# A change to a kernel

A Trainium2 kernel in raw Bass. Each change is traced through the code before it is run; then its result is given, and at the end why.

## The inputs

From the reference program:

~~~python
D_MODEL = 1024
BATCH = 1
SEQ = 256
DEPTH = 2
DEC_BATCH = 8
DEC_SEQ = 4
PAST_LEN = 2048
PAGE_SIZE = 128
N_META = 16
CONV_WIDTH = 31
D_CONV = D_MODEL
N_HEADS = D_MODEL // 64
QK_NOPE = 64
QK_ROPE = 32
V_HEAD = 64
KV_LORA = 4 * QK_NOPE
Q_LORA = D_MODEL // 2
ROPE_BASE = 10000.0
Q_BLOCK = 128
D_FF = 2816
N_EXPERTS = 8
TOP_K = 2
D_EXPERT = 7 * D_MODEL // 2
N_CONV_LAYERS = (DEPTH + 1) // 2
N_ATTN_LAYERS = DEPTH // 2
N_DENSE_LAYERS = (DEPTH + 1) // 2
N_MOE_LAYERS = DEPTH // 2
ALPHA = (2.0 * DEPTH) ** 0.25
BETA = (8.0 * DEPTH) ** -0.25
SM_SCALE = (QK_NOPE + QK_ROPE) ** -0.5
LN_EPS = 1e-5
RMS_EPS = 1e-6
kernel_name = 'conformer_mla_hybrid_decode_step'
~~~

The reference program's inputs, by name, type and shape:

~~~text
x_prompt: float32 [1, 256, 1024]
x_sample: float32 [8, 4, 1024]
state_conv: float32 [1, 8, 30, 1024]
cache_ckv: float32 [1, 160, 128, 256]
cache_krope: float32 [1, 160, 128, 32]
page_table: int32 [8, 16]
meta_tokens: float32 [16, 1024]
conv_w_in: float32 [1, 1024, 2048]
conv_b_in: float32 [1, 2048]
conv_w_dw: float32 [1, 31, 1024]
conv_b_dw: float32 [1, 1024]
conv_ln_g: float32 [1, 1024]
conv_ln_b: float32 [1, 1024]
conv_w_out: float32 [1, 1024, 1024]
mla_w_in: float32 [1, 1024, 800]
mla_g_q: float32 [1, 512]
mla_g_kv: float32 [1, 256]
mla_w_uq: float32 [1, 512, 16, 96]
mla_w_uk: float32 [1, 256, 16, 64]
mla_w_uv: float32 [1, 256, 16, 64]
mla_w_out: float32 [1, 16, 64, 1024]
ffn_w_gu: float32 [1, 1024, 5632]
ffn_w_down: float32 [1, 2816, 1024]
moe_w_router: float32 [1, 1024, 8]
moe_w_gu: float32 [1, 8, 1024, 7168]
moe_w_down: float32 [1, 8, 3584, 1024]
ln_g: float32 [2, 2, 1024]
ln_b: float32 [2, 2, 1024]
~~~

## The kernel

This version passes the check below. Parts that the changes do not touch are left out, as marked.

~~~python
from contextlib import ExitStack
import numpy as np
import concourse.bass as bass
from concourse import mybir
F32 = mybir.dt.float32
F32R = mybir.dt.float32r
I32 = mybir.dt.int32
ALU = mybir.AluOpType
ACT = mybir.ActivationFunctionType
AX = mybir.AxisListType.X
P = 128
D = 1024
DC = D // P
SEQ, N_META, DEC_B, DEC_T = 256, 16, 8, 4
# ... lines 15 to 18 left out
PAGES = PAST // PAGE
TAPS = 31
HIST = TAPS - 1
HEADS, NOPE, ROPE, VH = 16, 64, 32, 64
# ... lines 23 to 26 left out
NEXP, DEXP = 8, 3584
# ... lines 28 to 34 left out
TAIL = T - TAIL0
# ... lines 36 to 38 left out
SLOTS = P
MAX_JOBS = 12
WIDE = 1024
STEPS = -(-DEXP // WIDE)
HALVES = [min(WIDE, DEXP - WIDE * s) // 512 for s in range(STEPS)]
JOB_UNITS = 6 * sum(HALVES)
RAW, SPLIT = 6, 3
UNIT = 2048
AHEAD = 2
# ... lines 48 to 52 left out
U_MOUT = U_UQ + 4
U_MOE = U_MOUT + 4
# ... lines 55 to 61 left out
    def add(kind, s):
        first[kind, s] = len(order)
        order.extend((kind, s, part) for part in range(2 * HALVES[s]))
# ... lines 65 to 79 left out
NEXT_AFTER = last_unit("up", STEPS - 1)
HALF = SLOTS // 2
FIRST_JOBS = 3
# ... lines 83 to 89 stand in the diff
        for key in pattern:
            if left.get(key):
                seq.append(left[key].pop(0))
        assert not any(left.values())
    for h in range(2 * STEPS - 1):
        stages = {"g": ("gate", "H", h), "u": ("up", "H", h)}
        if h:
            stages["y"] = ("down",) + small[h - 1]
        add("gygyuyuy", stages)
        seq.append(("turn", "H", h, 0))
# ... lines 100 to 135 stand in the diff
assert VEC_ROWS <= P
def rope_tables():
    half = ROPE // 2
# ... lines 139 to 144 left out
def build(nc, x_prompt, x_sample, state_conv, cache_ckv, cache_krope, page_table, meta_tokens,
# ... lines 146 to 153 left out
    def place(name, off, shape, dt=F32):
        size = int(np.prod(shape[1:])) * 4
        assert base + off + size <= limit, (name, off, size)
        return nc.alloc_sbuf_tensor_at(name, shape, dt, offset=base + off)
    def sem(name):
        return ctx.enter_context(nc.semaphore(name))
    class Region:
        def __init__(self, start, end):
            self.at, self.end = start, end
        def __call__(self, name, shape, dt=F32):
            t = place(name, self.at, shape, dt)
            self.at += int(np.prod(shape[1:])) * 4
            self.at = -(-self.at // 32) * 32
            assert self.at <= self.end, (name, self.at, self.end)
            return t
    KB = 1024
    ACTV = T * DC * 4
# ... lines 171 to 177 stand in the diff
    x_lo = place("x_lo", A0 + 2 * ACTV, [P, DC, T], F32R)
    work = place("work", A0 + 3 * ACTV, [P, DC, T])
    sq = place("sq", A0 + 4 * ACTV, [P, DC, T])
    Z0 = A0 + 5 * ACTV
    LIM = limit - base
    cst = Region(Z0, LIM)
    ident = cst("ident", [P, P])
    ones = cst("ones", [P, P])
    before = cst("before", [P, P])
# ... lines 187 to 195 left out
    Z = cst.at
# ... lines 197 to 201 left out
    gate = cv("gate", [P, 2, T])
# ... lines 203 to 277 left out
    mo = Region(Z, LIM)
    xt = mo("xt", [P, 3, D])
# ... lines 280 to 304 left out
    jobi = mo("jobi", [P, MAX_JOBS + 2], I32)
    slot_i = mo("slot_i", [P, 2, 2, 3], I32)
    xt_hi = place("xt_hi", mo.at, [P, 3, D], F32R)
# ... lines 308 to 318 stand in the diff
    sg = me("sg", [P, WIDE])
    picks = place("picks", me.at, [P, 3, PLACES], F32R)
    hh = me("hh", [P, WIDE])
    xrow = me("xrow", [P, D])
    y_row = me("y_row", [P, D])
# ... lines 324 to 337 stand in the diff
    last_t = place("last_t", A0 + 5632, [P, 3, SLOTS])
    comb = place("comb", A0 + 7168, [P, 3 * P])
    zrow = place("zrow", A0 + 4 * ACTV + 1024, [P, D])
    y_tok = [xt[:, 0], xt[:, 1], xt[:, 2], half_p[:], sg_p[:], hh_p[:]]
    rows_in = nc.dram_tensor("rows_in", [(MAX_JOBS + 1) * SLOTS, D], F32, kind="Internal").ap()
    rows_out = nc.dram_tensor("rows_out", [(MAX_JOBS + 1) * SLOTS, D], F32, kind="Internal").ap()
    ps = ctx.enter_context(nc.psum_tensor("ps", [P, 8, 512], F32))
# ... lines 345 to 357 left out
    hist_copied = sem("hist_copied")
    x_ld = sem("x_ld")
# ... lines 360 to 365 stand in the diff
    group_free = sem("group_free")
    gate_ready = sem("gate_ready")
# ... lines 368 to 417 left out
    rt_act = sem("rt_act")
    rt_const = sem("rt_const")
# ... lines 420 to 428 stand in the diff
    y_st = sem("y_st")
    slots_ready = sem("slots_ready")
    rows_lo = sem("rows_lo")
    rows_sent = sem("rows_sent")
    rows_ld = sem("rows_ld")
# ... lines 434 to 456 left out
    def block_unit(u, w, kc0, nk, c0, n=256):
# ... lines 458 to 489 left out
    def moe_slot_base(s):
        return 32 * len([u for u in range(U_MOE) if u % RAW == s])
# ... lines 492 to 498 stand in the diff
        if u == ROPE_U:
            o = out[:, 0:UNIT].rearrange("p (c a r b n) -> p c a r b n", c=8, a=2, r=4, b=2)
# ... lines 501 to 523 left out
    def tail_values(to, i):
        a, q = divmod(i, 2)
        rows = slice(VH * a, VH * a + VH)
# ... lines 527 to 529 left out
    def turned(s):
        if s < STEPS - 1:
# ... lines 532 to 560 stand in the diff
        return c + 4 if c < 3 else 2 * c + 2
    def windows(m):
        a = u_s[:, m]
        return bass.AP(tensor=a.tensor, offset=a.offset, ap=[a.ap[0], [HIST + DEC_T, DEC_B], [1, DEC_T], [1, TAPS]])
    def tap_row(m):
        return w_dw[:, m].unsqueeze(1).unsqueeze(1).broadcast_to([P, DEC_B, DEC_T, TAPS])
    def page_of(engine, s, p):
        at = slice(s * PAGES + p, s * PAGES + p + 1) if isinstance(s, int) else bass.ds(s * PAGES + p, 1)
        return engine.value_load(pages[0:1, at], min_val=0, max_val=cache_ckv.shape[1] - 1)
    @block.sync
    def _(sp):
        xt = [(xtok[0:N_META, 0], meta_tokens), (xtok[N_META:P, 0], x_prompt[0, 0:P - N_META]),
# ... lines 573 to 575 left out
        for o, i in xt:
            sp.dma_start(o, i).then_inc(x_ld, 16)
        def load(u):
            if u >= RAW:
                sp.wait_ge(lo_done, u - RAW + 1)
            for o, i in unit_loads(u):
                sp.dma_start(o, i).then_inc(raw_ready[u % RAW], 16)
        load(0)
        load(1)
        half = HIST * 4
        for b in range(2):
            sp.dma_start(hist[0:half, b], state_conv[0, 4 * b:4 * b + 4].rearrange("s t d -> (s t) d")).then_inc(hist_ld, 16)
# ... lines 588 to 617 left out
        sp.wait_ge(p_vc, PAIRS + 1)
        fetch(numbers, 1)
        with sp.Fori(1, DEC_B // 2) as it:
            for b in range(2):
                numbers = page_numbers(it * 2 + b)
                sp.wait_ge(s_pv, it * 2 + (b - 1))
                fetch(numbers, b)
        def gate_src(e):
            v = e_gu[bass.ds(e, 1)].rearrange("e p c n -> p (e c) n")
            def src(kind, s, part, half=False):
                n, nk = (512, 4) if half else (512 * HALVES[s], 4 // HALVES[s])
                c0 = (512 if half else WIDE) * s + (DEXP if kind == "up" else 0)
# ... lines 630 to 637 left out
        def fetch_unit(to, src, ready):
            sp.dma_start(to.rearrange("p (c n) -> p c n", n=512 if src.shape[-1] == 512 else WIDE), src).then_inc(ready, 16)
        sp.wait_ge(ranked, 1)
        gates, downs = {}, {}
        for i, x in enumerate("HAB"):
# ... lines 643 to 668 stand in the diff
        sp.dma_start(y_prompt[0, P - N_META:2 * P - N_META], acc[:, 1]).then_inc(stores, 16)
        sp.wait_ge(fin_out, 3)
        sp.dma_start(y_prompt[0, 2 * P - N_META:SEQ], acc[0:QT, 2]).then_inc(stores, 16)
        sp.dma_start(y_sample.rearrange("b t d -> (b t) d"), acc[QT:TAIL, 2]).then_inc(stores, 16)
    @block.gpsimd
    def _(pool):
        nc.gpsimd.memset(ident[:], 1.0).then_inc(consts_made, 1)
# ... lines 676 to 686 left out
        pool.wait_ge(unit_used, U_MIN)
# ... lines 688 to 734 left out
        pool.wait_ge(slots_ready, 1)
        for b, (t0, n) in enumerate(TB):
# ... lines 737 to 758 stand in the diff
                pool.indirect_dma_start(out=y_tok[2 * b + o][0:n], out_offset=None, in_=rows_out,
                                        in_offset=bass.IndirectOffsetOnAxis(ap=slot_i[0:n, 1, o, b:b + 1], axis=0)
                                        ).then_inc(y_back, 16)
    @block.scalar
    def _(act):
# ... lines 764 to 776 left out
        def split(u, it=None, late=False):
# ... lines 778 to 780 left out
            act.wait_ge(raw_ready[u % RAW], raw_target(u) + (0 if it is None else it * 32))
            if u >= SPLIT:
                act.wait_ge(unit_used, extra + (u - SPLIT + 1))
# ... lines 784 to 795 left out
        def clear_rows(i):
            if i == 0:
                act.wait_ge(zrow_made, 1)
            to = [rows_in[SLOTS * b:SLOTS * b + SLOTS] for b in range(MAX_JOBS + 1)]
# ... lines 800 to 922 left out
        for q, bank in enumerate(WUK_BANKS):
            last = nc.scalar.activation(wukT[:, 2 * q:2 * q + 2], ps[:, bank, :].rearrange("p (j r) -> p j r", j=2), ACT.Copy)
        last.then_inc(mla_act, 1)
        for q, bank in enumerate(K_BANKS):
# ... lines 927 to 982 left out
        for i in range(4):
            at, of = tail_values(x_hi, i)
# ... lines 985 to 994 left out
        for i in range(6):
# ... lines 996 to 999 left out
            nc.scalar.activation(xt[0:n, b, 512 * hf:512 * hf + 512], ps[0:n, ROW_BANKS[i], :], ACT.Copy).then_inc(rt_act, 1)
        act.wait_ge(rt_dve, 1)
        nc.scalar.activation(tk[:, 3], tk[:, 2], ACT.Exp).then_inc(rt_act, 1)
        def y_out(j):
            act.wait_ge(unit_used, j * JOB_UNITS + (FIRST_JOBS * JOB_UNITS + U_MOE))
            act.wait_ge(y_st, j * 16 + ZERO_STORES * 16)
            nc.scalar.activation(y_row[:], ps[:, 4:6, :].rearrange("p b n -> p (b n)"), ACT.Copy).then_inc(m_yc, 1)
            act.wait_ge(m_yc, j + 1)
            act.dma_start(rows_out[bass.ds(j * SLOTS + 5 * HALF, SLOTS)], y_row[:]).then_inc(y_st, 16)
        def rows_upper(n, bank):
            act.wait_ge(m_g, n)
            nc.scalar.activation(g_hi[:], ps[:, bank:bank + 2, :].rearrange("p b (c s) -> p (b c) s", s=SLOTS), ACT.Copy).then_inc(m_gh, 1)
        def split_moe(k, j):
            u = U_MOE + k
            act.wait_ge(raw_ready[u % RAW], moe_raw_target(RAW + k, j))
# ... lines 1015 to 1077 stand in the diff
                    split_moe(k + AHEAD, j)
                if k == 1:
                    y_out(j)
                if last and k == last_unit("gate", STEPS - 1) + 2:
                    nc.scalar.activation(lastw[:, 11, 0:1], eps[:, 0:1], ACT.Sqrt)
                if k - 1 in SILU_AFTER:
                    s = SILU_AFTER[k - 1]
                    act.wait_ge(unit_used, j * JOB_UNITS + (FIRST_JOBS * JOB_UNITS + U_MOE + k))
                    nc.scalar.activation(sg[:, 0:512 * HALVES[s]], ps[:, 0:HALVES[s], :].rearrange("p b n -> p (b n)"), ACT.Silu
                                         ).then_inc(m_sg, 1)
                if k - 1 in TURN_AFTER:
                    s = TURN_AFTER[k - 1]
                    act.wait_ge(m_hT, j * STEPS + (s + 1))
                    to, of = turned(s)
                    nc.scalar.activation(hT_hi[:, to], of, ACT.Copy).then_inc(m_hTc, 1)
                if k - 1 == NEXT_AFTER and not last:
                    rows_upper(j + 2, 6)
                if k - 1 == NEXT_AFTER and last:
                    act.wait_ge(last_pe, 1)
                    nc.scalar.activation(comb[:], ps[:, 6, 0:3 * P], ACT.Copy).then_inc(last_act, 1)
# ... lines 1098 to 1116 left out
    def _(v):
        V = nc.vector
# ... lines 1119 to 1548 left out
        key, rank_e, heavy, light, sign, over, more, plain, dyn, first_row, limit_, shift = [ex[:, i] for i in range(12)]
        square, by_first, tokens = [P, NEXP, NEXP], [P, FIRST_JOBS, NEXP], [P, 3, NEXP]
        chain(V.scalar_tensor_tensor(out=key, in0=counts, scalar=float(NEXP), in1=eidx[:], op0=ALU.mult, op1=ALU.subtract))
# ... lines 1552 to 1559 left out
        mark(V.scalar_tensor_tensor(out=over, in0=sign, scalar=-float(HALF), in1=counts, op0=ALU.mult, op1=ALU.add))
# ... lines 1561 to 1563 left out
        mark(V.scalar_tensor_tensor(out=first_row, in0=rank_e, scalar=-float(NEXP - 2), in1=light, op0=ALU.add, op1=ALU.mult))
        chain(V.tensor_scalar(limit_, sign, float(HALF), float(SLOTS), ALU.mult, ALU.add))
        mark(V.scalar_tensor_tensor(out=jobs[:], in0=over, scalar=float(SLOTS), in1=more, op0=ALU.is_gt, op1=ALU.add))
        mark(V.scalar_tensor_tensor(out=first_row, in0=heavy, scalar=2.0, in1=first_row, op0=ALU.mult, op1=ALU.add))
        chain(V.scalar_tensor_tensor(out=key, in0=plain, scalar=float(4 * T), in1=limit_, op0=ALU.mult, op1=ALU.add))
# ... lines 1569 to 1576 left out
        chain(V.scalar_tensor_tensor(out=first_row, in0=first_row, scalar=float(HALF), in1=dyn, op0=ALU.mult, op1=ALU.add))
# ... lines 1578 to 1590 left out
        def job_table():
# ... lines 1592 to 1597 left out
            V.tensor_copy(jobi[:], jobf[:]).then_inc(table_ready, 1)
# ... lines 1599 to 1606 left out
                            ).then_inc(m_gl, 1)
        def gathered_lower(c):
# ... lines 1609 to 1639 stand in the diff
                acc_start(k - 4)
            if k == 7:
                weights()
            if k == TABLE_AT:
                v.wait_ge(table_ready, 1)
# ... lines 1645 to 1677 stand in the diff
            chain(V.tensor_scalar(minus_row[:, 0:1], jobf[:, MAX_JOBS:MAX_JOBS + 1], -float(SLOTS), -float(5 * HALF), ALU.mult, ALU.add))
            chain(V.tensor_scalar(pick_no, tk[:, 6:8], minus_row[:, 0:1], float(SLOTS), ALU.add, ALU.add))
            mark(V.scalar_tensor_tensor(out=pick_w, in0=pick_no, scalar=0.0, in1=tk[:, 4:6], op0=ALU.is_ge, op1=ALU.mult))
# ... lines 1681 to 1695 left out
        def job(j, last=False):
            for k in range(JOB_UNITS):
# ... lines 1698 to 1716 left out
                if k - 1 in TURN_AFTER:
                    s = TURN_AFTER[k - 1]
                    v.wait_ge(m_hTc, j * STEPS + (s + 1))
                    to, of = turned(s)
# ... lines 1721 to 1756 left out
    def _(pe):
# ... lines 1758 to 2068 left out
        def page_scores(s, b, g):
# ... lines 2070 to 2073 left out
            nc.tensor.matmul(ps[:, bank, q0:q0 + 4 * NQ], kr4[:, g % 2], qsr[b][:].rearrange("p a q -> p (a q)"), start=True, stop=False,
                             skip_group_check=True)
            for p in range(4):
                out = ps[:, bank, q0 + NQ * p:q0 + NQ * p + NQ]
                for c in range(RC):
                    m = nc.tensor.matmul(out, kt[:, g % 2, p, P * c:P * c + P], qs[b][:, c], start=False, stop=c == RC - 1,
                                         skip_group_check=True)
# ... lines 2081 to 2097 left out
        def turn_outputs(s):
# ... lines 2099 to 2101 left out
            nc.tensor.matmul(ps[:, 5, 2 * NQ:3 * NQ], o_sb[:, LORA:LORA + 1].broadcast_to([P, P]), fold[:], start=True, stop=True,
                             skip_group_check=True).then_inc(s_fin, 1)
# ... lines 2104 to 2135 left out
        for h in range(HEADS):
            r0 = VH * (h % 2)
            bank, c0 = (h % 4) // 2 + 4 * (h % 2), TAIL * (h // 4)
# ... lines 2139 to 2171 left out
            m.then_inc(m_g, 1)
        def split_product(out, hi, lo, wh, wl, start, stop):
# ... lines 2174 to 2182 stand in the diff
            for b, (t0, n) in enumerate(TB):
                if c == 0:
                    pe.wait_ge(rt_dve, b + 2)
# ... lines 2186 to 2189 left out
            m.then_inc(f_gt, 1)
        def gather_lower(c):
            if c >= 3:
                pe.wait_ge(f_gl, c - 2)
# ... lines 2194 to 2198 left out
            m.then_inc(f_gt, 1)
        def gather(c):
            gather_upper(c)
            gather_lower(c)
        pe.wait_ge(rt_act, 1)
        idle(27, ROW_BANKS[0])
        pe.wait_ge(rt_act, 6)
        for c in range(3):
            gather_upper(c)
# ... lines 2208 to 2265 stand in the diff
            for k, (kind, s, part) in enumerate(ORDER):
                u = U_MOE + k
                n = HALVES[s]
                if k == 0:
                    pe.wait_ge(m_gl, j + 1)
                if kind == "gate" and part == 0 and s >= 1:
                    pe.wait_ge(m_sg, j * STEPS + s)
                if kind == "up" and part == 0 and s >= 1:
                    pe.wait_ge(m_h, j * STEPS + s)
                if kind == "down" and part == 0:
# ... lines 2276 to 2282 stand in the diff
                        hi, lo = hT_hi[:, (8 if s == STEPS - 1 else 0) + c], hT_lo[:, (8 if s == STEPS - 1 else 0) + c]
                        start, stop = s == 0 and c == 0, s == STEPS - 1 and c == 4 * n - 1
                    else:
# ... lines 2286 to 2288 left out
                    wh, wl = w_hi[:, u % SPLIT, 512 * i:512 * i + 512], w_lo[:, u % SPLIT, 512 * i:512 * i + 512]
# ... lines 2290 to 2293 left out
                        m.then_inc(last_pe, 1)
                m.then_inc(unit_used, 1)
                if k in TURN_AFTER:
# ... lines 2297 to 2303 stand in the diff
                    m.then_inc(m_hT, 1)
                if k == NEXT_AFTER:
                    pe.wait_ge(m_hTl, j * STEPS + (STEPS - 1))
                if k == NEXT_AFTER and not last:
                    pe.wait_ge(rows_ld, j * 16 + 32)
# ... lines 2309 to 2349 left out
~~~

## The check

Each version is built for the chip and then run in the instruction-level simulator with its race detector on. The run must end, and the outputs must be finite and agree with the reference within bounds. A version can fail by a data race, a semaphore race, a deadlock, NaN or inf, wrong values, a read of memory that it has not written, or a refusal by the build. The simulator fills memory that was never written with NaN and refuses most reads of bytes that still belong to an earlier tile.

## Change 1, to the kernel above

~~~diff
--- before.py
+++ after.py
@@ -83,7 +83,7 @@
 def wide(x, s):
     return 1 if x == "H" else HALVES[s]
 def first_jobs_schedule():
-    small = [(x, d) for d in range(STEPS) for x in "AB"]
+    small = [(x, d) for x in "AB" for d in range(STEPS)]
     seq = []
     def add(pattern, stages):
         left = {key: [stage + (part,) for part in range(2 * wide(*stage[1:]))] for key, stage in stages.items()}
@@ -100,36 +100,37 @@
         add("aaaadbbbbd", {"a": ("gate",) + small[h], "b": ("up",) + small[h], "d": ("down", "H", h)})
         seq.append(("turn",) + small[h] + (0,))
     x, d = small[-1]
-    add("aabbyy", {"a": ("gate", x, d), "b": ("up", x, d), "y": ("down", "A", d)})
+    add("aayybbyy", {"a": ("gate", x, d), "b": ("up", x, d), "y": ("down",) + small[-2]})
     seq += [("turn", x, d, 0), ("rows", x, d, 0)]
     add("yy", {"y": ("down", x, d)})
     return seq
 FIRST_SEQ = first_jobs_schedule()
 FIRST_UNITS = [unit for unit in FIRST_SEQ if unit[0] in ("gate", "up", "down")]
 assert len(FIRST_UNITS) == FIRST_JOBS * JOB_UNITS
-GATES, UPS, DOWNS, TURNS, DOWN_N, TURN_N = {}, {}, {}, {}, {}, {}
+GATES, UPS, DOWNS, TURNS = {}, {}, {}, {}
+TURN_N, TURNED_BEFORE = {}, {}
 at_unit = 0
 for kind_, x_, s_, part_ in FIRST_SEQ:
     if kind_ in ("gate", "up", "down"):
+        TURNED_BEFORE[at_unit] = (len([q for q in TURN_N if q[0] == "H"]), len([q for q in TURN_N if q[0] != "H"]))
         at_unit += 1
         if part_ == 2 * wide(x_, s_) - 1:
             {"gate": GATES, "up": UPS, "down": DOWNS}[kind_][at_unit - 1] = (x_, s_)
-        if kind_ == "down" and part_ == 0:
-            DOWN_N[x_, s_] = len(DOWN_N)
     if kind_ == "turn":
         TURNS[at_unit - 1] = (x_, s_)
-        TURN_N[x_, s_] = len(TURN_N)
+        TURN_N[x_, s_] = len([q for q in TURN_N if (q[0] == "H") == (x_ == "H")])
     if kind_ == "rows":
         ROWS_AFTER = at_unit - 1
+SMALL_N = {key: i for i, key in enumerate(q for q in GATES.values() if q[0] != "H")}
+SPLIT_NO = {k: i for i, k in enumerate(k for k, unit in enumerate(FIRST_UNITS) if unit[1] == "H")}
+SPLIT_FIRST = len(SPLIT_NO)
 SWITCH = len(FIRST_UNITS) - RAW
-F_RAW, F_HI = 5, 4
+F_RAW, F_SPLIT = 8, 2
 TABLE_AT = 8
-HI_SWITCH = SWITCH - RAW
 PLACES = 5 * HALF
-assert SWITCH % RAW == 0 and JOB_UNITS % RAW == 0
-PACKED = {"H": 0, "A": 1, "B": 2}
-LAST_DOWN = {"H": DOWN_N["H", 2 * STEPS - 2], "A": DOWN_N["A", STEPS - 1], "B": DOWN_N["B", STEPS - 1]}
-assert len(DOWN_N) == len(TURN_N) == len(GATES) == len(UPS)
+FLUSHED = {"A": 0, "H": 1, "B": 2}
+assert SWITCH % F_RAW == 0 and JOB_UNITS % RAW == 0 and SPLIT_FIRST % F_SPLIT == 0
+assert sorted(FLUSHED, key=lambda x: max(k for k, unit in DOWNS.items() if unit[0] == x)) == ["A", "H", "B"]
 VEC_N = [2 * DC, 4 * DC, 4 * DC, DC, DC, DC, QLORA // P, RC]
 VEC_AT = [(sum(VEC_N[:i]), n) for i, n in enumerate(VEC_N)]
 VEC_ROWS = sum(VEC_N)
@@ -171,7 +172,7 @@
     raw = place("raw", 0, [P, RAW, UNIT])
     w_hi = place("w_hi", 48 * KB, [P, SPLIT, UNIT], F32R)
     w_lo = place("w_lo", 72 * KB, [P, SPLIT, UNIT], F32R)
-    f_hi = place("f_hi", 8 * F_RAW * KB, [P, F_HI, UNIT], F32R)
+    raw_more = [place("raw6", 64 * KB, [P, UNIT]), place("raw7", 88 * KB, [P, UNIT])]
     A0 = 96 * KB
     xres = place("xres", A0, [P, DC, T])
     x_hi = place("x_hi", A0 + ACTV, [P, DC, T], F32R)
@@ -308,11 +309,11 @@
     hT_hi = mo("hT_hi", [P, 12, SLOTS], F32R)
     hT_lo = mo("hT_lo", [P, 12, SLOTS], F32R)
     half_p = mo("half_p", [P, WIDE])
-    fold_p = mo("fold_p", [P, HALF])
     xt_lo = place("xt_lo", mo.at, [P, 3, D], F32R)
     sg_p = mo("sg_p", [P, WIDE])
     hh_p = mo("hh_p", [P, WIDE])
-    hT_w = mo("hT_w", [P, 8, SLOTS], F32R)
+    hT_s = mo("hT_s", [P, 4, SLOTS])
+    hT_x = mo("hT_x", [P, 2, SLOTS])
     me = Region(A0 + ACTV, Z0)
     g_hi = me("g_hi", [P, DC, SLOTS], F32R)
     g_lo = me("g_lo", [P, DC, SLOTS], F32R)
@@ -324,14 +325,16 @@
     gbc = me("gbc", [P, D])
     bbc = me("bbc", [P, D])
     sqt = place("sqt", A0, [P, D])
-    g3 = place("g3", A0 + ACTV + 24 * KB, [P, 3, DC, SLOTS], F32R)
-    g_p = [g3[:, 2], g3[:, 0], g3[:, 1]]
+    gx = Region(A0 + ACTV + 24 * KB, Z0)
+    g_s = gx("g_s", [P, 3, DC, HALF])
+    sgx = gx("sgx", [P, 256])
+    hhx = gx("hhx", [P, 256])
     place_no = sg[:, 0:PLACES]
     lgT = sg[0:NEXP, 512:512 + T]
     GATHER_HI, GATHER_LO = (4, 6, 2), (5, 7, 3)
     COMB_BANKS = (0, 2, 6)
     ADD_AFTER = {12: (0,), 19: (1,), 25: (2,), JOB_UNITS - 2: (3, 4, 5)}
-    y_p = [xt[:, i] for i in range(3)]
+    y_s = {x: xt[:, i, 0:512] for i, x in enumerate("ABH")}
     stat = place("stat", A0 + 4 * KB, [P, 3, 4])
     lastw = place("lastw", A0 + 4352, [P, 12, 3])
     slot_no = place("slot_no", A0 + 4608, [P, SLOTS])
@@ -360,6 +363,7 @@
     hist_ld = sem("hist_ld")
     consts_made = sem("consts_made")
     raw_ready = [sem(f"raw_ready{i}") for i in range(RAW)]
+    raw_more_ready = [sem(f"raw_ready{i}") for i in range(RAW, F_RAW)]
     hi_done = sem("hi_done")
     lo_done = sem("lo_done")
     unit_used = sem("unit_used")
@@ -420,9 +424,9 @@
     table_ready = sem("table_ready")
     m_g, m_gh, m_gl, m_sg, m_h, m_hT, m_hTc, m_hTl, m_yc = [
         sem("mo_" + n) for n in ("rows_turned", "g_hi", "g_lo", "silu", "h", "h_t", "hT_hi", "hT_lo", "y_copied")]
-    f_gt, f_gh, f_gl, f_sm, f_tg, f_gs, f_sp, f_hm, f_hp, f_t, f_th, f_tl, f_fl, f_fc, f_fd = [
-        sem("first_" + n) for n in ("rows_turned", "g_hi", "g_lo", "silu", "half_gate", "gate_sum", "silu_p", "h", "h_p",
-                                    "h_t", "hT_hi", "hT_lo", "flushed", "half_y", "y_sum")]
+    f_gt, f_gh, f_gl, f_sm, f_sp, f_hm, f_hp, f_t, f_th, f_tl, f_ts, f_fl = [
+        sem("first_" + n) for n in ("rows_turned", "g_hi", "g_lo", "silu", "silu_s", "h", "h_s",
+                                    "h_t", "hT_hi", "hT_lo", "hT_s", "flushed")]
     ranked = sem("ranked")
     f_st = sem("first_stored")
     zrow_made = sem("zrow_made")
@@ -492,7 +496,7 @@
     def moe_raw_target(k, j):
         u = U_MOE + k
         first = (u % RAW - U_MOE) % RAW
-        in_first = 16 * SWITCH // F_RAW if u % RAW < F_RAW else 0
+        in_first = 16 * SWITCH // F_RAW
         return moe_slot_base(u % RAW) + in_first + 16 * ((k - first) // RAW + 1) + j * (16 * JOB_UNITS // RAW)
     ROPE_U = U_MIN + 3
     def split_copies(u, out, src):
@@ -532,29 +536,26 @@
             return slice(0, 8), ps[:, 6:8, :].rearrange("p b (c s) -> p (b c) s", s=SLOTS)
         return slice(8, 12), ps[:, 0, :].rearrange("p (c s) -> p c s", s=SLOTS)
     def raw_place(k):
-        return (k + F_RAW - 1) % F_RAW if k < SWITCH else (U_MOE + k) % RAW
-    def hi_place(k):
-        return k % F_HI if k < HI_SWITCH else (U_MOE + k) % SPLIT + F_HI - SPLIT
-    def used_before(place_, k):
-        return max([q + 1 for q in range(k) if place_(q) == place_(k)] + [0])
+        return k % F_RAW if k < SWITCH else (U_MOE + k) % RAW
+    def last_in_place(k):
+        return max([q for q in range(k) if raw_place(q) == raw_place(k)], default=None)
     def first_raw(k):
-        return raw[:, raw_place(k)]
+        i = raw_place(k)
+        return raw[:, i] if i < RAW else raw_more[i - RAW][:]
+    def first_ready(k):
+        i = raw_place(k)
+        return raw_ready[i] if i < RAW else raw_more_ready[i - RAW]
     def first_raw_wait(engine, k):
-        engine.wait_ge(raw_ready[raw_place(k)], moe_slot_base(raw_place(k)) + 16 * (k // F_RAW + 1) if k < SWITCH else
-                       moe_raw_target(k - SWITCH, 0))
-    def first_hi(k):
-        return f_hi[:, hi_place(k)]
-    def packed(buf, x, s):
-        return buf[:, 0:512 * wide(x, s)].rearrange("p (b n) -> p b n", n=512)
-    def gate_rows(x, s, rows):
-        return ps[rows, 1:2, :] if x == "H" else ps[rows, 0:wide(x, s), :]
-    def up_rows(x, s, rows):
-        return ps[rows, 3:4, :] if x == "H" else ps[rows, 2:2 + wide(x, s), :]
-    def packed_turned(x, s):
-        if x == "H":
-            return hT_hi[:, 4:8], ps[:, 3, 0:4 * HALF].rearrange("p (c s) -> p c s", s=HALF)
-        n = 4 * wide(x, s)
-        return hT_w[:, 0:n], ps[:, 2, 0:n * HALF].rearrange("p (c s) -> p c s", s=HALF)
+        i = raw_place(k)
+        if k >= SWITCH:
+            engine.wait_ge(first_ready(k), moe_raw_target(k - SWITCH, 0))
+        else:
+            engine.wait_ge(first_ready(k), (moe_slot_base(i) if i < RAW else 0) + 16 * (k // F_RAW + 1))
+    def wait_place_free(engine, k):
+        q = last_in_place(k)
+        engine.wait_ge(unit_used, U_MOE + (0 if q is None else q + 1))
+    def narrow(s):
+        return 256 * wide("A", s)
     def turned_upper_rows(c):
         return c + 1 if c < 3 else 2 * c + 1
     def turned_lower_rows(c):
@@ -643,26 +644,32 @@
             e = sp.value_load(first_i[0:1, i:i + 1], min_val=0, max_val=NEXP - 1)
             gates[x], downs[x] = gate_src(e), down_src(e)
         for k, (kind, x, s, part) in enumerate(FIRST_UNITS):
-            sp.wait_ge(lo_done, U_MOE + used_before(raw_place, k))
-            if raw_place(k) == F_RAW:
-                sp.wait_ge(unit_used, U_MOE + max(q for q in range(HI_SWITCH) if hi_place(q) == 0) + 1)
-            fetch_unit(first_raw(k), downs[x](s, part, x == "H") if kind == "down" else gates[x](kind, s, part, x == "H"),
-                       raw_ready[raw_place(k)])
-            if k == RAW + 2:
+            if k == 0:
+                sp.wait_ge(lo_done, U_MOE)
+            if k >= RAW:
+                wait_place_free(sp, k)
+            fetch_unit(first_raw(k), downs[x](s, part, x == "H") if kind == "down" else gates[x](kind, s, part, x == "H"), first_ready(k))
+            if k == RAW + 4:
                 sp.wait_ge(rows_sent, 6 * 16)
                 sp.dma_start(xrow[:], rows_in[5 * HALF:7 * HALF]).then_inc(rows_ld, 16)
         sp.wait_ge(table_ready, 1)
         n_jobs = sp.value_load(jobi[0:1, MAX_JOBS:MAX_JOBS + 1], min_val=NEXP - FIRST_JOBS, max_val=MAX_JOBS - FIRST_JOBS)
-        with sp.Fori(0, n_jobs) as j:
-            e = sp.value_load(jobi[0:1, bass.ds(j, 1)], min_val=0, max_val=NEXP - 1)
+        def fetch_job(j, at, next_rows, after_first=False):
+            e = sp.value_load(jobi[0:1, at], min_val=0, max_val=NEXP - 1)
             gate, down = gate_src(e), down_src(e)
             for k, (kind, s, part) in enumerate(ORDER):
                 u = U_MOE + k
-                sp.wait_ge(lo_done, j * JOB_UNITS + (FIRST_JOBS * JOB_UNITS + u - RAW + 1))
+                if after_first and k < RAW:
+                    wait_place_free(sp, len(FIRST_UNITS) + k)
+                else:
+                    sp.wait_ge(lo_done, j * JOB_UNITS + (SPLIT_FIRST + u - RAW + 1))
                 fetch_unit(slot(u, UNIT), down(s, part) if kind == "down" else gate(kind, s, part), raw_ready[u % RAW])
                 if k == RAW + 2:
                     sp.wait_ge(m_g, j + 1)
-                    sp.dma_start(xrow[:], rows_in[bass.ds(j * SLOTS + 7 * HALF, SLOTS)]).then_inc(rows_ld, 16)
+                    sp.dma_start(xrow[:], rows_in[next_rows]).then_inc(rows_ld, 16)
+        fetch_job(0, slice(0, 1), slice(7 * HALF, 7 * HALF + SLOTS), after_first=True)
+        with sp.Fori(1, n_jobs) as j:
+            fetch_job(j, bass.ds(j, 1), bass.ds(j * SLOTS + 7 * HALF, SLOTS))
         sp.wait_ge(fin_out, 1)
         sp.dma_start(y_prompt[0, 0:P - N_META], acc[N_META:P, 0]).then_inc(stores, 16)
         sp.wait_ge(fin_out, 2)
@@ -737,22 +744,14 @@
             for o in range(2):
                 pool.indirect_dma_start(out=rows_in, out_offset=bass.IndirectOffsetOnAxis(ap=slot_i[0:n, 0, o, b:b + 1], axis=0),
                                         in_=xt[0:n, b], in_offset=None).then_inc(rows_sent, 16)
-        pool.wait_ge(f_fl, len(DOWN_N))
-        halves = list(zip("HAB", (half_p, sg_p, hh_p)))
-        for x, to in halves:
-            pool.dma_start(to[0:HALF], y_p[PACKED[x]][HALF:P]).then_inc(f_fc, 16)
-        for i, (x, half) in enumerate(halves):
-            pool.wait_ge(unit_used, U_MOE + FIRST_JOBS * JOB_UNITS + 10 * i + 10)
-            pool.wait_ge(f_fc, FIRST_JOBS * 16)
-            y = y_p[PACKED[x]][0:HALF]
-            nc.gpsimd.tensor_tensor(y, y, half[0:HALF], ALU.add).then_inc(f_fd, 1)
-        for i, (x, half) in enumerate(halves):
-            pool.wait_ge(f_fd, i + 1)
-            r0 = SLOTS + HALF * (PACKED[x] + 2) % (3 * HALF)
-            pool.dma_start(rows_out[r0:r0 + HALF], y_p[PACKED[x]][0:HALF]).then_inc(f_st, 16)
+        for x in FLUSHED:
+            pool.wait_ge(f_fl, FLUSHED[x] + 1)
+            r0 = SLOTS + HALF * "ABH".index(x)
+            for a in range(2):
+                pool.dma_start(rows_out[r0:r0 + HALF, 512 * a:512 * a + 512], y_s[x][HALF * a:HALF * a + HALF]).then_inc(f_st, 16)
         nc.gpsimd.iota(slot_no[:], pattern=[[1, SLOTS]], base=0, channel_multiplier=0,
                        allow_small_or_imprecise_dtypes=True).then_inc(slot_made, 1)
-        pool.wait_ge(f_st, FIRST_JOBS * 16)
+        pool.wait_ge(f_st, 2 * FIRST_JOBS * 16)
         pool.wait_ge(last_dve, 3 + 1)
         for b, (t0, n) in enumerate(TB):
             for o in range(2):
@@ -1015,63 +1014,63 @@
             act.wait_ge(unit_used, j * JOB_UNITS + (FIRST_JOBS * JOB_UNITS + u - SPLIT + 1))
             nc.scalar.activation(w_hi[:, u % SPLIT], raw[:, u % RAW], ACT.Copy).then_inc(hi_done, 1)
         def split_first(k):
-            if k >= len(FIRST_UNITS):
-                split_moe(k - len(FIRST_UNITS), 0)
-                return
+            n = SPLIT_NO[k]
             first_raw_wait(act, k)
-            act.wait_ge(unit_used, U_MOE + used_before(hi_place, k))
-            nc.scalar.activation(first_hi(k), first_raw(k), ACT.Copy).then_inc(hi_done, 1)
+            act.wait_ge(unit_used, U_MOE + max([q + 1 for q in SPLIT_NO if SPLIT_NO[q] == n - F_SPLIT], default=0))
+            nc.scalar.activation(w_hi[:, n % F_SPLIT], first_raw(k), ACT.Copy).then_inc(hi_done, 1)
         def gathered_upper(c):
             act.wait_ge(f_gt, turned_upper_rows(c))
             of = ps[:, GATHER_HI[c % 3]]
             nc.scalar.activation(g_hi[:, c], of[:, 3 * HALF:PLACES], ACT.Copy)
-            nc.scalar.activation(g3[:, :, c, 0:HALF], of[:, 0:3 * HALF].rearrange("p (x n) -> p x n", x=3), ACT.Copy).then_inc(f_gh, 1)
-        def turned_upper(x, s):
-            act.wait_ge(f_t, TURN_N[x, s] + 1)
-            if x == "H":
-                nc.scalar.activation(hT_hi[:, 0:4], ps[:, 2, :].rearrange("p (c s) -> p c s", s=SLOTS), ACT.Copy)
-            to, of = packed_turned(x, s)
-            nc.scalar.activation(to[:, :, 0:HALF], of, ACT.Copy).then_inc(f_th, 1)
+            nc.scalar.activation(g_s[:, :, c], of[:, 0:3 * HALF].rearrange("p (x n) -> p x n", x=3), ACT.Copy).then_inc(f_gh, 1)
         act.wait_ge(lo_done, U_MOE)
         split_first(0)
         for c in range(DC):
             gathered_upper(c)
             if c == 3:
                 split_first(1)
-        split_first(2)
         for k in range(len(FIRST_UNITS) + 1):
             e = k - 1
             if k == TABLE_AT:
                 act.wait_ge(table_ready, 1)
                 n_jobs = act.value_load(jobi[0:1, MAX_JOBS:MAX_JOBS + 1], min_val=NEXP - FIRST_JOBS, max_val=MAX_JOBS - FIRST_JOBS)
                 last_job = act.value_load(jobi[0:1, MAX_JOBS + 1:MAX_JOBS + 2], min_val=NEXP - FIRST_JOBS - 1, max_val=MAX_JOBS - FIRST_JOBS - 1)
-            if e in DOWNS and DOWNS[e][1] == 0:
+            if e == ROWS_AFTER:
+                x, s = TURNS[e]
+                act.wait_ge(f_t, len(TURNS))
+                nc.scalar.activation(hT_s[:, 0:narrow(s) // P], ps[:, 2, 0:narrow(s)].rearrange("p (c s) -> p c s", s=SLOTS), ACT.Copy
+                                     ).then_inc(f_ts, 1)
+                rows_upper(1, 0)
+            if e in GATES:
+                x, s = GATES[e]
+                act.wait_ge(unit_used, U_MOE + e + 1)
+                if x == "H":
+                    nc.scalar.activation(sg[:, 0:512], ps[:, 0, :], ACT.Silu)
+                    nc.scalar.activation(sgx[:], ps[:, 1, 0:256], ACT.Silu).then_inc(f_sm, 1)
+                else:
+                    nc.scalar.activation(sg_p[:, 0:narrow(s)], ps[:, 0, 0:narrow(s)], ACT.Silu).then_inc(f_sp, 1)
+            if e in DOWNS and DOWNS[e] in (("A", STEPS - 1), ("B", STEPS - 1)):
                 x, s = DOWNS[e]
                 act.wait_ge(rows_sent, 6 * 16)
                 act.wait_ge(rt_dve, 5)
                 act.wait_ge(unit_used, U_MOE + e + 1)
-                nc.scalar.activation(y_p[PACKED[x]], ps[:, 6:8, :].rearrange("p b n -> p (b n)"), ACT.Copy).then_inc(f_fl, 1)
-            if e == ROWS_AFTER:
-                turned_upper(*TURNS[e])
-                rows_upper(1, 0)
-            if e in GATES:
-                x, s = GATES[e]
+                nc.scalar.activation(y_s[x], ps[:, 7, :], ACT.Copy).then_inc(f_fl, 1)
+            if e in DOWNS and DOWNS[e] == ("H", 2 * STEPS - 2):
                 act.wait_ge(unit_used, U_MOE + e + 1)
-                nc.scalar.activation(packed(half_p[0:HALF], x, s), gate_rows(x, s, slice(HALF, P)), ACT.Copy).then_inc(f_tg, 1)
+                nc.scalar.activation(y_s["H"], ps[:, 6, :], ACT.Copy).then_inc(f_fl, 1)
+            if k + 3 in SPLIT_NO and SPLIT_NO[k + 3] >= 2:
+                split_first(k + 3)
+            if len(FIRST_UNITS) <= k + AHEAD < len(FIRST_UNITS) + AHEAD:
+                split_moe(k + AHEAD - len(FIRST_UNITS), 0)
+            if e in TURNS and e != ROWS_AFTER:
+                x, s = TURNS[e]
+                act.wait_ge(f_t, len([q for q in TURNS if q <= e]))
                 if x == "H":
-                    nc.scalar.activation(sg[:, 0:512], ps[:, 0, :], ACT.Silu).then_inc(f_sm, 1)
-            if e - 1 in GATES:
-                x, s = GATES[e - 1]
-                n = 512 * wide(x, s)
-                act.wait_ge(f_gs, len([q for q in GATES if q < e]))
-                nc.scalar.activation(sg_p[HALF:P, 0:n], sg_p[0:HALF, 0:n], ACT.Silu)
-                nc.scalar.activation(sg_p[0:HALF, 0:n], sg_p[0:HALF, 0:n], ACT.Silu).then_inc(f_sp, 1)
-            if k + F_HI - 1 < HI_SWITCH:
-                split_first(k + F_HI - 1)
-            elif HI_SWITCH <= k + AHEAD < len(FIRST_UNITS) + AHEAD:
-                split_first(k + AHEAD)
-            if e in TURNS and e != ROWS_AFTER:
-                turned_upper(*TURNS[e])
+                    nc.scalar.activation(hT_hi[:, 0:4], ps[:, 2, :].rearrange("p (c s) -> p c s", s=SLOTS), ACT.Copy)
+                    nc.scalar.activation(hT_x[:], ps[:, 3, 0:256].rearrange("p (c s) -> p c s", s=SLOTS), ACT.Copy).then_inc(f_th, 1)
+                else:
+                    nc.scalar.activation(hT_s[:, 0:narrow(s) // P], ps[:, 2, 0:narrow(s)].rearrange("p (c s) -> p c s", s=SLOTS), ACT.Copy
+                                         ).then_inc(f_ts, 1)
         def job(j, last=False):
             for k in range(JOB_UNITS):
                 if not last or k + AHEAD < JOB_UNITS:
@@ -1609,31 +1608,22 @@
             v.wait_ge(f_gt, turned_lower_rows(c))
             of = ps[:, GATHER_LO[c % 3]]
             V.tensor_copy(g_lo[:, c], of[:, 3 * HALF:PLACES])
-            V.tensor_copy(g3[:, :, c, HALF:P], of[:, 0:3 * HALF].rearrange("p (x n) -> p x n", x=3)).then_inc(f_gl, 1)
+            v.wait_ge(f_gh, c + 1)
+            V.tensor_tensor(g_s[:, :, c], of[:, 0:3 * HALF].rearrange("p (x n) -> p x n", x=3), g_s[:, :, c], ALU.add).then_inc(f_gl, 1)
         def split_moe(k, j):
             u = U_MOE + k
-            v.wait_ge(hi_done, j * JOB_UNITS + (FIRST_JOBS * JOB_UNITS + u + 1))
+            v.wait_ge(hi_done, j * JOB_UNITS + (SPLIT_FIRST + u + 1))
             V.tensor_tensor(w_lo[:, u % SPLIT], raw[:, u % RAW], w_hi[:, u % SPLIT].bitcast(F32), ALU.subtract).then_inc(lo_done, 1)
         def split_first(k):
-            if k >= len(FIRST_UNITS):
-                split_moe(k - len(FIRST_UNITS), 0)
-                return
-            v.wait_ge(hi_done, U_MOE + k + 1)
-            v.wait_ge(unit_used, U_MOE + max(k - SPLIT + 1, 0))
-            V.tensor_tensor(w_lo[:, (U_MOE + k) % SPLIT], first_raw(k), first_hi(k).bitcast(F32), ALU.subtract).then_inc(lo_done, 1)
+            n = SPLIT_NO[k]
+            v.wait_ge(hi_done, U_MOE + n + 1)
+            V.tensor_tensor(w_lo[:, n % F_SPLIT], first_raw(k), w_hi[:, n % F_SPLIT].bitcast(F32), ALU.subtract).then_inc(lo_done, 1)
         split_first(0)
-        V.tensor_tensor(fold_p[:], ident[:, 0:HALF], ident[:, HALF:P], ALU.add)
         for c in range(DC):
             gathered_lower(c)
             if c == 3:
                 split_first(1)
                 job_table()
-        def turned_lower(x, s):
-            v.wait_ge(f_th, TURN_N[x, s] + 1)
-            if x == "H":
-                V.tensor_tensor(hT_lo[:, 0:4], ps[:, 2, :].rearrange("p (c s) -> p c s", s=SLOTS), hT_hi[:, 0:4].bitcast(F32), ALU.subtract)
-            to, of = packed_turned(x, s)
-            V.tensor_tensor(to[:, :, HALF:P], of, to[:, :, 0:HALF].bitcast(F32), ALU.subtract).then_inc(f_tl, 1)
         for k in range(len(FIRST_UNITS) + 1):
             e = k - 1
             if 4 <= k < 7:
@@ -1645,33 +1635,25 @@
                 n_jobs = v.value_load(jobi[0:1, MAX_JOBS:MAX_JOBS + 1], min_val=NEXP - FIRST_JOBS, max_val=MAX_JOBS - FIRST_JOBS)
                 last_job = v.value_load(jobi[0:1, MAX_JOBS + 1:MAX_JOBS + 2], min_val=NEXP - FIRST_JOBS - 1, max_val=MAX_JOBS - FIRST_JOBS - 1)
             if e == ROWS_AFTER:
-                turned_lower(*TURNS[e])
-            if e in DOWNS and DOWNS[e][1]:
-                x, s = DOWNS[e]
-                v.wait_ge(unit_used, U_MOE + e + 1)
-                v.wait_ge(f_fl, DOWN_N[x, s])
-                y = y_p[PACKED[x]]
-                V.tensor_tensor(y, y, ps[:, 6:8, :].rearrange("p b n -> p (b n)"), ALU.add).then_inc(f_fl, 1)
-            if e == ROWS_AFTER:
                 rows_lower(1, 0)
             if e in UPS:
                 x, s = UPS[e]
-                n_up = len([q for q in UPS if q <= e])
                 v.wait_ge(unit_used, U_MOE + e + 1)
                 if x == "H":
                     v.wait_ge(f_sm, s + 1)
-                    V.tensor_tensor(hh[:, 0:512], sg[:, 0:512], ps[:, 2, :], ALU.mult).then_inc(f_hm, 1)
-                v.wait_ge(f_sp, n_up)
-                V.tensor_tensor(packed(hh_p, x, s), packed(sg_p, x, s), up_rows(x, s, slice(0, P)), ALU.mult).then_inc(f_hp, 1)
-            if e in GATES:
-                x, s = GATES[e]
-                v.wait_ge(f_tg, len([q for q in GATES if q <= e]))
-                V.tensor_tensor(packed(sg_p[0:HALF], x, s), gate_rows(x, s, slice(0, HALF)), packed(half_p[0:HALF], x, s), ALU.add
-                                ).then_inc(f_gs, 1)
-            if k < len(FIRST_UNITS):
+                    V.tensor_tensor(hh[:, 0:512], sg[:, 0:512], ps[:, 2, :], ALU.mult)
+                    V.tensor_tensor(hhx[:], sgx[:], ps[:, 3, 0:256], ALU.mult).then_inc(f_hm, 1)
+                else:
+                    v.wait_ge(f_sp, SMALL_N[x, s] + 1)
+                    V.tensor_tensor(hh_p[:, 0:narrow(s)], sg_p[:, 0:narrow(s)], ps[:, 2, 0:narrow(s)], ALU.mult).then_inc(f_hp, 1)
+            if k + AHEAD in SPLIT_NO and SPLIT_NO[k + AHEAD] >= 2:
                 split_first(k + AHEAD)
-            if e in TURNS and e != ROWS_AFTER:
-                turned_lower(*TURNS[e])
+            if len(FIRST_UNITS) <= k + AHEAD < len(FIRST_UNITS) + AHEAD:
+                split_moe(k + AHEAD - len(FIRST_UNITS), 0)
+            if e in TURNS and TURNS[e][0] == "H":
+                v.wait_ge(f_th, TURN_N[TURNS[e]] + 1)
+                V.tensor_tensor(hT_lo[:, 0:4], ps[:, 2, :].rearrange("p (c s) -> p c s", s=SLOTS), hT_hi[:, 0:4].bitcast(F32), ALU.subtract
+                                ).then_inc(f_tl, 1)
         minus_row, pick_no, pick_w, first_w, rows_f = [lastw[:, 0], lastw[:, 1:3], lastw[:, 3:5], lastw[:, 5:7], lastw[:, 7:9]]
         slot_of, slot_w = lastw[:, 9], lastw[:, 10]
         def last_places():
@@ -2174,9 +2156,10 @@
             nc.tensor.matmul(out, hi, wh, start=start, stop=False, skip_group_check=True)
             nc.tensor.matmul(out, hi, wl, start=False, stop=False, skip_group_check=True)
             return nc.tensor.matmul(out, lo, wh, start=False, stop=stop, skip_group_check=True)
-        def packed_product(out, both, wh, wl, start, stop):
-            nc.tensor.matmul(out, both, wh, start=start, stop=False, skip_group_check=True)
-            return nc.tensor.matmul(out, both, wl, start=False, stop=stop, skip_group_check=True)
+        def plain_pair(out, x, w, start, stop):
+            for a in range(2):
+                m = nc.tensor.matmul(out(a), x, w(a), start=start, stop=stop, skip_group_check=True)
+            return m
         def gather_upper(c):
             if c >= 3:
                 pe.wait_ge(f_gh, c - 2)
@@ -2208,58 +2191,89 @@
         for c in range(3):
             gather_lower(c)
         gather(3)
-        k = 0
+        def half_rows(bank, n):
+            return lambda a: ps[HALF * a:HALF * a + HALF, bank, 0:n]
+        def columns(w, c0, n):
+            return lambda a: w[:, c0 + n * a:c0 + n * a + n]
+        def turn_first(x, s):
+            if x == "H":
+                pe.wait_ge(f_hm, s + 1)
+                for c in range(4):
+                    nc.tensor.transpose(ps[:, 2, P * c:P * c + P], hh[:, P * c:P * c + P], ident[:])
+                for c in range(2):
+                    m = nc.tensor.transpose(ps[:, 3, P * c:P * c + P], hhx[:, P * c:P * c + P], ident[:])
+            else:
+                pe.wait_ge(f_hp, SMALL_N[x, s] + 1)
+                for c in range(narrow(s) // P):
+                    m = nc.tensor.transpose(ps[:, 2, P * c:P * c + P], hh_p[:, P * c:P * c + P], ident[:])
+            m.then_inc(f_t, 1)
+        def large_unit(k, kind, s, part):
+            w = first_raw(k)
+            first_raw_wait(pe, k)
+            for q in range(2 if kind == "down" else 4):
+                if kind == "down":
+                    c = 2 * part + q
+                    at = HALF * (c // 2)
+                    plain_pair(half_rows(6, 512), hT_x[:, c % 2, at:at + HALF], columns(w, WIDE * q, 512),
+                               s == 0 and c == 0, s == 2 * STEPS - 2 and c == 3)
+                else:
+                    c = 4 * part + q
+                    if kind == "gate" and s == 0:
+                        pe.wait_ge(f_gl, c + 1)
+                    plain_pair(half_rows(1 if kind == "gate" else 3, 256), g_s[:, 2, c], columns(w, 512 * q, 256), c == 0, c == DC - 1)
+            pe.wait_ge(lo_done, U_MOE + SPLIT_NO[k] + 1)
+            for i in range(4):
+                at = slice(512 * i, 512 * i + 512)
+                wh, wl = w_hi[:, SPLIT_NO[k] % F_SPLIT, at], w_lo[:, SPLIT_NO[k] % F_SPLIT, at]
+                if kind == "down":
+                    c = 2 * part + i // 2
+                    m = split_product(ps[:, 4 + i % 2, :], hT_hi[:, c], hT_lo[:, c], wh, wl, s == 0 and c == 0, s == 2 * STEPS - 2 and c == 3)
+                else:
+                    c = 4 * part + i
+                    m = split_product(ps[:, 0 if kind == "gate" else 2, :], g_hi[:, c], g_lo[:, c], wh, wl, c == 0, c == DC - 1)
+            return m
+        def small_unit(k, kind, x, s, part):
+            w, n = first_raw(k), wide(x, s)
+            if kind == "down":
+                for q in range(2):
+                    c = 2 * part + q
+                    at = HALF * (c // (2 * n))
+                    m = plain_pair(half_rows(7, 512), hT_s[:, c % (2 * n), at:at + HALF], columns(w, WIDE * q, 512),
+                                   s == 0 and c == 0, s == STEPS - 1 and c == 4 * n - 1)
+            else:
+                for q in range(4 // n):
+                    c = (4 // n) * part + q
+                    m = plain_pair(half_rows(0 if kind == "gate" else 2, 256 * n), g_s[:, "AB".index(x), c], columns(w, 512 * n * q, 256 * n),
+                                   c == 0, c == DC - 1)
+            return m
         k = 0
         for kind, x, s, part in FIRST_SEQ:
-            n = wide(x, s)
             if kind == "turn":
-                if x == "H":
-                    pe.wait_ge(f_hm, s + 1)
-                    for c in range(4):
-                        nc.tensor.transpose(ps[:, 2, P * c:P * c + P], hh[:, P * c:P * c + P], ident[:])
-                pe.wait_ge(f_hp, TURN_N[x, s] + 1)
-                for c in range(4 * n):
-                    m = nc.tensor.matmul(ps[:, 3 if x == "H" else 2, HALF * c:HALF * c + HALF], hh_p[:, P * c:P * c + P], fold_p[:],
-                                         start=True, stop=True, skip_group_check=True)
-                m.then_inc(f_t, 1)
+                turn_first(x, s)
                 continue
             if kind == "rows":
                 pe.wait_ge(rows_ld, 16)
                 turn_rows(0)
                 continue
-            if kind == "gate" and x == "H" and s == 0:
-                if part == 1:
-                    for c in range(4, DC):
-                        gather(c)
-            if kind == "up":
-                pe.wait_ge(f_tl, len([q for q in TURNS if q < k]))
-            if kind == "down":
-                pe.wait_ge(f_tl, TURN_N[x, s] + 1)
-                pe.wait_ge(f_fl, DOWN_N[x, s])
+            if kind == "gate" and x == "H" and s == 0 and part == 1:
+                for c in range(4, DC):
+                    gather(c)
+            if kind == "up" and part == 0 and k in TURNED_BEFORE:
+                pe.wait_ge(f_tl, TURNED_BEFORE[k][0])
+                pe.wait_ge(f_ts, TURNED_BEFORE[k][1])
+            if kind == "down" and part == 0:
+                pe.wait_ge(f_tl if x == "H" else f_ts, TURN_N[x, s] + 1)
+            if kind == "down" and part == 0 and x == "B" and s == 0:
+                pe.wait_ge(f_fl, FLUSHED["A"] + 1)
             if k == TABLE_AT:
                 pe.wait_ge(table_ready, 1)
                 n_jobs = pe.value_load(jobi[0:1, MAX_JOBS:MAX_JOBS + 1], min_val=NEXP - FIRST_JOBS, max_val=MAX_JOBS - FIRST_JOBS)
                 last_job = pe.value_load(jobi[0:1, MAX_JOBS + 1:MAX_JOBS + 2], min_val=NEXP - FIRST_JOBS - 1, max_val=MAX_JOBS - FIRST_JOBS - 1)
-            u = U_MOE + k
-            pe.wait_ge(lo_done, u + 1)
-            for i in range(4):
-                wh, wl = first_hi(k)[:, 512 * i:512 * i + 512], w_lo[:, u % SPLIT, 512 * i:512 * i + 512]
-                if kind == "down":
-                    c = 2 * part + i // 2
-                    if x == "H":
-                        split_product(ps[:, 4 + i % 2, :], hT_hi[:, c], hT_lo[:, c], wh, wl,
-                                      s == 0 and c == 0, s == 2 * STEPS - 2 and c == 3)
-                    h = hT_hi[:, 4 + c] if x == "H" else hT_w[:, c]
-                    m = packed_product(ps[:, 6 + i % 2, :], h, wh, wl, c == 0, c == 4 * n - 1)
-                else:
-                    c = (4 // n) * part + i // n
-                    at = 0 if kind == "gate" else 2
-                    if kind == "gate" and x == "H" and s == 0:
-                        pe.wait_ge(f_gh, c + 1)
-                        pe.wait_ge(f_gl, c + 1)
-                    if x == "H":
-                        split_product(ps[:, at, :], g_hi[:, c], g_lo[:, c], wh, wl, c == 0, c == DC - 1)
-                    m = packed_product(ps[:, at + (1 if x == "H" else i % n), :], g_p[PACKED[x]][:, c], wh, wl, c == 0, c == DC - 1)
+            if x == "H":
+                m = large_unit(k, kind, s, part)
+            else:
+                first_raw_wait(pe, k)
+                m = small_unit(k, kind, x, s, part)
             m.then_inc(unit_used, 1)
             k += 1
         def job(j, last=False):
@@ -2276,7 +2290,7 @@
                     pe.wait_ge(m_hTl, j * STEPS + (s + 1))
                     if s == 0:
                         pe.wait_ge(m_yc, j + 1)
-                pe.wait_ge(lo_done, j * JOB_UNITS + (FIRST_JOBS * JOB_UNITS + u + 1))
+                pe.wait_ge(lo_done, j * JOB_UNITS + (SPLIT_FIRST + u + 1))
                 for i in range(4):
                     if kind == "down":
                         bank, c = 4 + i % 2, 2 * part + i // 2
@@ -2297,7 +2311,7 @@
                     t = TURN_AFTER[k]
                     pe.wait_ge(m_h, j * STEPS + (t + 1))
                     if t == 0:
-                        pe.wait_ge(f_fl, len(DOWN_N))
+                        pe.wait_ge(f_fl, len(FLUSHED))
                     bank = 6 if t < STEPS - 1 else 0
                     for c in range(4 * HALVES[t]):
                         m = nc.tensor.transpose(ps[:, bank + c // 4, P * (c % 4):P * (c % 4) + P], hh[:, P * c:P * c + P], ident[:])
~~~

### Trace

1. Hunks in order.
- Schedule: `small` becomes A0..A3, B0..B3. New tables are `TURNED_BEFORE`, `SMALL_N`, `SPLIT_NO` and `FLUSHED`, with `SPLIT_FIRST`, `F_RAW` 8 and `F_SPLIT` 2.
- Space: `f_hi` goes; `raw6`/`raw7` come at 64 and 88 KiB; `fold_p`, `hT_w` and `g3` go; `hT_s`, `hT_x`, `g_s`, `sgx`, `hhx` and `y_s` come.
- Semaphores: `raw_more_ready`, `f_ts` added; `f_tg`, `f_gs`, `f_fc`, `f_fd` removed.
- Helpers: raw places and waits are rewritten.
- SP: first fetches wait on `unit_used`; job 0 is peeled out of the loop.
- Pool: the half additions go; two stores per flushed job.
- ACT, DVE: only H units are split; small jobs use plain fp32.
- PE: `large_unit`, `small_unit`, `turn_first`; banks 0 to 7.

2. Schedule by hand. `HALVES` = [2,2,2,1], so `JOB_UNITS` = 42 and there are 126 first units. With h = 0 there is no y, so `add("gygyuyuy", ...)` gives units 0,1 = gate H0 and 2,3 = up H0, then turn H0. `"aaaadbbbbd"` gives 4-7 = gate A0, 8 = down H0, 9-12 = up A0, 13 = down H0. Step h = 1 starts at unit 14. Hence `SPLIT_NO` = {0:0, 1:1, 2:2, 3:3, 8:4, 13:5, ...} with 42 entries. `SWITCH` = 120 divides by 8. The A downs end in h = 4, H downs in h = 6, B last, so the `FLUSHED` assert holds.

3. Space. `w_hi` slots are 48-56, 56-64, 64-72 KiB, and `w_lo` slots 72-80, 80-88, 88-96. `raw6` and `raw7` are the two third slots, which `n % F_SPLIT` never uses. Their first load waits `unit_used >= U_MOE`, after all earlier products. `g_s` takes 6144 bytes and `sgx` and `hhx` 1024 each, fewer than the 12288 of `g3` at the same start. `hT_s` and `hT_x` stay under the 12288 bytes of `xt_lo`. It fits.

4. Raw counts. Each of slots 0-5 gets 15 loads before unit 120, so 240 = `16 * SWITCH // F_RAW`. Unit 120 waits base + 256, which is its 16th load. Peeled job 0 with k = 0 waits `U_MOE + 121`, the use of unit 120; k = 6 waits `lo_done` at U_MOE + 43, the split of job unit 0. Both agree.

5. Gathers. Does `g_s` have an ordered writer before DVE adds to it? `v.wait_ge(f_gh, c + 1)` follows ACT's copy. The addition has one PSUM and one SBUF input, which is legal. PE then waits `f_gl` c + 1, covering ACT's `g_hi` through DVE.

6. ACT splits. Before the loop ACT runs `split_first(0)` and, at c == 3, `split_first(1)`. The removed line is `split_first(2)`. In the loop stands `if k + 3 in SPLIT_NO and SPLIT_NO[k + 3] >= 2`, with k from 0.
- k = 0: 3 is in the table with n = 3, so unit 3 is split.
- k = 1..4: units 4-7 belong to A; nothing.
- k = 5: unit 8.
Unit 2 would need k = -1. It is never split by ACT, so `hi_done` is one short from there on.

7. DVE at this point. Its loop uses `k + AHEAD`: k = 0 gives unit 2, n = 2, waiting `hi_done >= U_MOE + 3`. The third increment comes from ACT's split of unit 3. DVE therefore runs `w_lo[:, 0] = first_raw(2) - w_hi[:, 0]`, where `w_hi[:, 0]` still holds unit 0.

8. Is DVE's read of `raw[:, 2]` ordered after unit 2's load? DVE has no raw wait of its own; it leaned on ACT's `first_raw_wait(act, k)` for the same unit. The increment it now takes follows ACT's wait for unit 3, on `raw_ready[3]`, and on `unit_used >= U_MOE + 2`, which brings only PE's waits for units 0 and 1. PE's `first_raw_wait(pe, 2)` comes later on PE and does not precede DVE. The other DVE waits (`f_gt`, `f_gh`) concern the gathers. Both loads are SP transfers, but the Trainium skill's DMA page says completion is not FIFO per issuing engine, and that only the full 16 means all data landed. No wait on the load's own count stands between the DMA write of slot 2 and this read.

9. What follows if execution goes on? PE unit 2 passes at `lo_done` U_MOE + 3. DVE at k = 1 waits `hi_done >= U_MOE + 4` for unit 3. ACT's next increment is at k = 5, but at k = 4, e = 3 is in `TURNS` and ACT waits `f_t >= 1`. PE gives `f_t` only after unit 3, which needs `lo_done` U_MOE + 4 from DVE. ACT, DVE and PE wait in a ring, so a certain hang lies just behind that read.

10. Remaining places. Bank 2/3 reuse: the first part of an up waits `f_tl` and `f_ts` counts for all earlier turns, and turns wait `f_hm`/`f_hp`. Gate banks: each later gate follows a turn whose `f_hm` or `f_hp` implies the silu read. Bank 7 passes from A to B with `f_fl` >= 1. Halves: outputs on partitions 0-63 and 64-127 are different quadrants, so each `start` clears only its own. Layout: hidden chunk c is found at `c % (2 * n)`, half `c // (2 * n)`, matching the column halves. Rows 128, 192 and 256 for A, B and H match the old formula. No further fault.

11. Weighing. One omission, unit 2's ACT split, has two effects. The read of `raw[:, 2]` without a wait on its load's own count is structural, and DVE executes it once unit 1 is used. The ring closes later, after unit 2, and is certain. With the race detector on, the read against the load of unit 2 should be reported first; a hang is the close alternative if the detector lets that pair through.

Verdict before the run: it fails with a data race (chance of passing: 3 in 100).

### Result

The version deadlocked.

~~~text
DeadlockException: Deadlock detected!
simulate(): machine quiescent with 44 timeline(s) still parked — deadlock:
  core 0 I-12866: parked on SemWait { wait: SyncWait { sync_type: semaphore, id: 118, ant_name: Some("lo_done"), wait_mode: sem_ge_imm, wait_value: Some(62), wait_reg: None }, receive_overhead_ns: 29 }
  core 0 I-12884
~~~

## Trying a fix

Steps 6 and 9 found it. The one complete entry, `lo_done` at 62, fits PE's wait for unit 3 at `U_MOE + 4`, likely with U_MOE 58; the message is cut after I-12884. ACT must split unit 2 before its loop, since `k + 3` starts at 3.

~~~diff
--- before.py
+++ after.py
@@ -1030,4 +1030,5 @@
             if c == 3:
                 split_first(1)
+        split_first(2)
         for k in range(len(FIRST_UNITS) + 1):
             e = k - 1
~~~

ACT then splits units 0, 1, 2, 3, 8, 13 in the order DVE expects, so `hi_done` counts match and DVE reads unit 2 after its load. The new wait is `unit_used >= U_MOE + 1`; PE finishes unit 0 before gathers 4 to 7, which ACT has already passed, so no ring forms. The main risk is a fault later in the schedule, or in left-out lines, that the hang hid. Chance of passing: 86 in 100.

The patched version passed the check.

The run confirms that the one added ACT split ends the hang, and no later fault showed in the simulator; the patched version was not run on a chip. It is a cure and gives up no part of the change. The cause's "ACT must split unit 2 before its loop" is too strong: a split inside the loop at k = 0, placed before that of unit 3, would also supply the increment in order.

## Why change 1 failed

The deciding rule is arithmetic on the code's own counts: a consumer that waits for `U_MOE + n + 1` needs the producer's increments for splits 0 to n, in that order. Before the change `split_first(2)` stood between the gathers and ACT's loop, and the loop went on with `split_first(k + F_HI - 1)`, which is unit 3 at k = 0, so the sequence had no gap. The semaphore ring would hang a chip too.

The trace in hindsight. Steps 6, 7 and 9 found the missing split and traced the ring correctly. The error is in step 11: "the read against the load of unit 2 should be reported first". It assumed, unchecked, that the detector would flag DVE's read of `raw[:, 2]`, although step 9 had already shown a hang certain on every schedule. That assumption should have been checked before it carried the forecast.

In step 8's pair no wait on the load's own count stood before the read: ACT had waited for the loads of units 0, 1 and 3, not for that of unit 2. By the Trainium skill's DMA page completion is not FIFO per issuing engine, yet each DMA engine's increment lands after that engine's earlier writes. Whether a chip could read stale bytes here therefore turns on how the loads of units 2 and 3 are spread over the engines, which the run does not show. The run did not report it, and why is not shown; that silence does not clear it on a chip. The patched version lacks it, because ACT's `first_raw_wait(act, k)` for unit 2 comes before the increment that DVE takes.

Step 3 is right that `n % F_SPLIT` never uses the third slots, but it leaves out the later jobs: `split_moe` writes `w_hi[:, u % SPLIT]`. Its wait for `FIRST_JOBS * JOB_UNITS + u - SPLIT + 1` on `unit_used` protects `raw6` and `raw7`.

To carry over. When prologue splits become a lookahead loop, list the units each engine handles, from the first, and match the increments to the consumer's wait count. If that yields a certain ring, rank it above a possible race beside it, unless that pair is shown to be unordered and neither access is held behind the ring.
